# A change to a kernel

A Trainium2 kernel in raw Bass. Each change is traced through the code before it is run; then its result is given, and at the end why.

## The inputs

From the reference program:

~~~python
D_MODEL = 1024
BATCH = 1
SEQ = 512
DEPTH = 1
N_MIXERS = 2
N_ATTN_LAYERS = (DEPTH + N_MIXERS - 1) // N_MIXERS
N_FOURIER_LAYERS = DEPTH // N_MIXERS
N_DIFF_HEADS = 8
DIFF_HEAD_DIM = D_MODEL // N_DIFF_HEADS // 2
DIFF_V_DIM = 2 * DIFF_HEAD_DIM
Q_BLOCK = 128
N_FOURIER_GROUPS = 4
FOURIER_GROUP_DIM = D_MODEL // N_FOURIER_GROUPS
N_EXPERT_GROUPS = 4
EXPERTS_PER_GROUP = 4
N_EXPERTS = N_EXPERT_GROUPS * EXPERTS_PER_GROUP
EXPERT_TOP_K = 2
D_EXPERT = D_MODEL // 2
N_ADA = 6
ADA_INIT_SCALE = 0.5
EPS = 1e-6
DEPTH_2 = 2
N_ATTN_HEADS = 8
HEAD_DIM = D_MODEL // 16
ATTN_DIM = N_ATTN_HEADS * HEAD_DIM
FORGET_BIAS_MEAN = 3.0
POOL_WINDOWS = (2, 4, 8, 16)
N_POOL_GROUPS = len(POOL_WINDOWS)
POOL_GROUP_DIM = D_MODEL // 8
POOL_DIM = N_POOL_GROUPS * POOL_GROUP_DIM
EVEN_IN_DIM = 3 * ATTN_DIM + N_ATTN_HEADS + POOL_DIM
EVEN_MIX_DIM = ATTN_DIM + POOL_DIM
CONV_DIM = D_MODEL
CONV_WIDTH = 31
D_FF = 2816
FFN_CONV_WIDTH = 3
N_EVEN = (DEPTH_2 + 1) // 2
def setup_inputs(seed=0):
    out = dict(first_inputs(seed))
    for name, value in second_inputs(seed + 1).items():
        if name != "x":
            out[name + "_2"] = value
    return out
def setup_inputs(seed=0):
    import zlib
    import numpy as np
    out = dict(_drawn_inputs(seed))
    spreads = {}
    factors = {'norm_mix': 5.969,
     'norm_ffn': 4.306,
     'attn_lam_q1': 200.0,
     'attn_lam_k1': 53.16,
     'attn_lam_q2': 8.0,
     'attn_lam_k2': 8.0,
     'attn_subln': 6.316,
     'router_group_b': 8.0,
     'router_expert_b': 8.0,
     'even_q_norm_g_2': 6.118,
     'even_k_norm_g_2': 4.964,
     'odd_dw_b_2': 3.254,
     'odd_ln_b_2': 6.627,
     'ffn_conv_b_2': 3.172}
    for name, (base, spread) in spreads.items():
        noise = np.random.default_rng([zlib.crc32(name.encode()), seed]).standard_normal(out[name].shape)
        drawn = base * np.exp(spread * noise) if base else spread * noise
        out[name] = __import__('jax').numpy.asarray(drawn.astype(out[name].dtype))
    for name, factor in factors.items():
        out[name] = (out[name] * factor).astype(out[name].dtype)
    return out
~~~

## The kernel

This version passes the check below. Parts that the changes do not touch are left out, as marked.

~~~python
from contextlib import ExitStack
import concourse.bass as bass
from concourse import mybir
F32 = mybir.dt.float32
F32R = mybir.dt.float32r
I32 = mybir.dt.int32
U32 = mybir.dt.uint32
ALU = mybir.AluOpType
ACT = mybir.ActivationFunctionType
AX = mybir.AxisListType
P = 128
T = 512
NT = T // P
D = 1024
KC = D // P
H = 8
DH = 64
NE = 16
NG = 4
# ... lines 20 to 22 left out
FC = FF // P
WIN = (2, 4, 8, 16)
TAPS = 31
SLOTS = 4
AHEAD = 2
# ... lines 28 to 36 left out
POOL_TAPS = 9
# ... lines 38 to 40 left out
class Cols:
    def __init__(self, widths):
        self.at, self.n = {}, 0
        for name, w in widths:
            self.at[name] = (self.n, w)
            self.n += w
    def __getitem__(self, name):
# ... lines 48 to 54 stand in the diff
              ("q_norm", 1), ("k_norm", 1), ("pool_scale", NG), ("odd_norm", KC), ("dw_b", KC),
              ("ln_g", KC), ("ln_b", KC), ("dw_w", KC * TAPS), ("ffn_norm", 2 * KC),
              ("ffn_w", 2 * FC * 2 * 3), ("ffn_b", 2 * FC * 2)])
class Stream:
    def __init__(self, sem, name, src, raw, hi, lo):
# ... lines 60 to 63 left out
        self.used = sem(f"{name}_used")
# ... lines 65 to 70 left out
    def split_hi(self, act, i, c):
        s = c % SLOTS
        act.wait_ge(self.loaded[s], i * 16 + 16 * (c // SLOTS + 1))
        act.wait_ge(self.used, i * SLOTS + (c + 1))
        act.activation(self.hi[:, s, :], self.raw[:, s, :], ACT.Copy).then_inc(self.hi_done, 1)
    def split_lo(self, dve, i, c):
        s = c % SLOTS
        dve.wait_ge(self.hi_done, i * SLOTS + (c + 1))
        dve.tensor_tensor(self.lo[:, s, :], self.raw[:, s, :], self.hi[:, s, :].bitcast(F32),
                          ALU.subtract).then_inc(self.lo_done, 1)
    def ready(self, pe, i, c):
        pe.wait_ge(self.lo_done, i * SLOTS + (SLOTS + c + 1))
    def multiplied(self, eng, i, c):
        eng.wait_ge(self.used, i * SLOTS + (SLOTS + c + 1))
    def parts(self, c, k, n=P):
        s = c % SLOTS
        return self.hi[:, s, k * n:(k + 1) * n], self.lo[:, s, k * n:(k + 1) * n]
class ExpertStream:
    def __init__(self, sem, src, ring, hi, lo, loaded):
# ... lines 90 to 93 left out
        self.used = sem("m_used")
    def load(self, sp, base, i, c):
        sp.wait_ge(self.lo_done, base + (c + 1))
        sp.dma_start(self.ring[:, c], self.src[bass.ds(i, 1), c]).then_inc(self.loaded[c][0], 16)
    def split_hi(self, act, base, lap, c):
        loaded, before = self.loaded[c % RING]
        act.wait_ge(loaded, lap * 16 + (before + 16 * (c // RING + 1)))
        act.wait_ge(self.used, base + (c + 1))
        act.activation(self.hi[c % PARTS_M], self.ring[:, c % RING], ACT.Copy).then_inc(self.hi_done, 1)
    def split_lo(self, dve, base, c):
        dve.wait_ge(self.hi_done, base + (c + 1))
        dve.tensor_tensor(self.lo[c % PARTS_M], self.ring[:, c % RING], self.hi[c % PARTS_M].bitcast(F32),
                          ALU.subtract).then_inc(self.lo_done, 1)
    def ready(self, pe, base, c):
        pe.wait_ge(self.lo_done, base + (RING + c + 1))
    def multiplied(self, eng, base, c):
        eng.wait_ge(self.used, base + (PARTS_M + c + 1))
    def parts(self, c, k, n):
        return self.hi[c % PARTS_M][:, k * n:(k + 1) * n], self.lo[c % PARTS_M][:, k * n:(k + 1) * n]
def build(nc, a, out):
    ctx = ExitStack()
    with ctx:
        def sb(name, shape, dt=F32, stack=ctx):
            return stack.enter_context(nc.sbuf_tensor(name, shape, dt))
        def sem(name):
            return ctx.enter_context(nc.semaphore(name))
        const = sb("const", [P, CONST.n])
        param = sb("param", [P, PARAM.n])
        x = sb("x", [P, KC, T])
        with ExitStack() as st:
            h_hi = sb("h_hi", [P, KC, T], F32R, stack=st)
            h_lo = sb("h_lo", [P, KC, T], F32R, stack=st)
# ... lines 126 to 131 stand in the diff
        mod = sb("mod", [P, 6 * KC])
        scale1 = sb("scale1", [P, KC])
        scale2 = sb("scale2", [P, KC])
        cond = sb("cond", [P, KC])
        gain_e = sb("gain_e", [P, KC])
        scrap = sb("scrap", [P, 1])
        at_p = tmp
# ... lines 139 to 153 left out
        lam_prod = sb("lam_prod", [P, 2])
        lam_exp = sb("lam_exp", [P, 2])
        neg_lam = sb("neg_lam", [P, 2])
        subln = sb("subln", [P, 1])
        o_ssq = sb("o_ssq", [P, NT, H])
        o_std = sb("o_std", [P, NT, H])
# ... lines 160 to 177 stand in the diff
                qk_sq = sb("qk_sq", [P, KC, T], stack=st2)
            c_rows = sb("c_rows", [P, H, T], stack=st)
            v2 = sb("v2", [P, NT, T], stack=st)
            u2 = sb("u2", [P, NG, 16 + T], stack=st)
# ... lines 182 to 209 left out
        with ExitStack() as st:
# ... lines 211 to 235 left out
            m_lo = sb("m_lo", [P, PARTS_M - SLOTS, 1024], F32R, stack=st)
            e_x = [e_x0, sb("e_x1", [P, D], stack=st)]
            e_y = [e_y0, sb("e_y1", [P, D], stack=st)]
        h_dram = nc.dram_tensor("h_dram", (T, D), F32, kind="Internal").ap()
# ... lines 240 to 245 stand in the diff
        def PR(name, i=0, w=None):
            s = PARAM[name]
            return param[:, s] if w is None else param[:, s.start + i:s.start + i + w]
        def PR_at(name, i, per=1, off=0):
            s = PARAM[name]
            at = i * per + (s.start + off)
            return param[:, at:at + 1] if isinstance(i, int) else param[:, bass.ds(at, 1)]
        sa = Stream(sem, "a", a["w_a"], raw, w_hi, w_lo)
# ... lines 254 to 257 left out
        in_ada = [sem(f"in_ada{q}") for q in range(4)]
        fetched = [sem(f"fetched{s}") for s in range(2)]
# ... lines 260 to 264 left out
        ada_step, mod_cols, mod_done = sems("ada_step mod_cols mod_done")
        adb_step = sem("adb_step")
# ... lines 267 to 269 left out
        acc_free, v_out = sems("acc_free v_out")
        lam_step, lam_mm, lam_e = sems("lam_step lam_mm lam_e")
        hd_ready, s_ready, s_free, nm_ready, exp_ready = sems("hd_ready s_ready s_free nm_ready exp_ready")
        r_ready, c_ready, a1_ready, a_ready = sems("r_ready c_ready a1_ready a_ready")
        tr_ready, pt_ready, o_ready, o_copied, o_squared = sems("tr_ready pt_ready o_ready o_copied o_squared")
# ... lines 275 to 300 left out
        def _(sp):
            sp.dma_start(const[:], a["const"]).then_inc(in_const, 16)
# ... lines 303 to 305 left out
            for q in range(4):
                sp.dma_start(ada[:, q], a["ada_a"][q]).then_inc(in_ada[q], 16)
# ... lines 308 to 334 left out
        def _(act):
            norm = [0]
            def rms_square(n, j, k, ready=None, src=x, sem=x_new):
                if ready is not None:
                    act.wait_ge(sem, ready + j + 1)
# ... lines 340 to 343 left out
            def two_squares(ready):
                for j, k in enumerate(LAST_FIRST):
                    if j == KC - 2:
                        sqrt_table()
                    act.wait_ge(x_new, ready + j + 1)
                    for half in range(2):
                        act.wait_ge(sq_free, KC * 2 + 2 * j + half + 1)
                        act.activation(tmp[:, (2 * j + half) % 4], x[:, k], ACT.Square,
                                       scale=PR("norm_final", k, 1) if half else 1.0).then_inc(sq_done, 1)
            def sqrt_table():
                act.activation(scrap[:], C("one"), ACT.Sqrt)
            def rms_squares(n, ready=None, src=x, order=range(KC), sem=x_new):
                for j, k in enumerate(order):
                    rms_square(n, j, k, ready, src, sem)
# ... lines 358 to 363 left out
            def rms_std(n):
                act.wait_ge(sq_free, 4 + KC * (n + 1))
                act.activation(std, ps[:, SSQ, 0:P], ACT.Sqrt, bias=C("eps"), scale=1.0 / D).then_inc(std_done, 1)
            def hi_parts(at, bias=None):
                for k in range(KC):
                    act.wait_ge(t_done, at + k + 1)
                    if bias is None:
                        ins = act.activation(h_hi[:, k], tmp[:, k % 4], ACT.Copy)
                    else:
                        ins = act.activation(h_hi[:, k], tmp[:, k % 4], ACT.Identity, bias=bias(k))
                    ins.then_inc(hhi_done, 1)
            act.wait_ge(in_const, 48)
            act.activation(cond[:], PR("c"), ACT.Silu).then_inc(cond_done, 1)
            act.wait_ge(in_x, 16)
            rms_squares(0)
# ... lines 379 to 401 stand in the diff
                    act.activation(at_p[:, t % 2 * 2 + half], at_p[:, t % 2 * 2 + half], ACT.Exp,
                                   bias=at_nm[:, t % 2, half:half + 1],
                                   accum_out=at_sum[:, t % 2, half:half + 1]).then_inc(exp_ready, 1)
# ... lines 405 to 411 stand in the diff
                act.wait_ge(o_squared, i * 8 + (t + 1))
                act.activation(junk[:, t % 2], o[:, t % NT, bass.ds((i * 2 + t // NT) * P, P)], ACT.Square,
# ... lines 414 to 423 stand in the diff
            exps(0, 0)
            exps(0, 1)
            evict_turned(0, 0)
            with act.Fori(0, H // 2 - 1) as i:
# ... lines 428 to 430 left out
            act.activation(o_std[:], o_ssq[:], ACT.Sqrt, bias=C("eps"), scale=1.0 / P).then_inc(o_std_done, 1)
            for k in range(KC):
                act.wait_ge(o_tr, k + 1)
                act.activation(h_hi[:, k], ps[:, k % 4], ACT.Copy, scale=subln[:, 0:1]).then_inc(hhi_done, 1)
# ... lines 435 to 443 left out
            act.activation(r44[:, 1], r44[:, 0], ACT.Exp).then_inc(route_exp, 1)
            act.wait_ge(route_sel, 2)
            act.activation(r4[:, 9], r4[:, 8], ACT.Exp).then_inc(route_exp, 1)
            act.sem_inc(silu_done, 1)
            act.sem_inc(y_evicted, 1)
            act.wait_ge(rounds_done, 1)
            n_rounds = act.value_load(rounds[0:1, 0:1], min_val=1, max_val=NT)
            def expert_tokens_hi(n):
                act.wait_ge(e_turned, n + 3)
                act.activation(e_hi[:].rearrange("p (b k) c -> p b (k c)", b=2), ps[:, 0:2], ACT.Copy).then_inc(e_hi_done, 1)
# ... lines 454 to 457 left out
            def hidden_hi(n):
                act.wait_ge(hid_turned, n + 2)
                act.activation(hid_hi[:].rearrange("p f c -> p (f c)"), ps[:, 4], ACT.Copy).then_inc(hid_hi_done, 1)
            def evict_y(base, c, n, s):
                sm.multiplied(act, base, c)
                act.wait_ge(y_free, n + 1)
                act.activation(e_y[s][:].rearrange("p (b c) -> p b c", b=2), ps[:, 5:7], ACT.Copy).then_inc(y_evicted, 1)
# ... lines 465 to 496 left out
            act.activation(std, ps[:, SSQ, 0:P], ACT.Sqrt, bias=C("eps"), scale=1.0 / D).then_inc(std_done, 1)
            act.wait_ge(rms_step, 2)
            act.activation(std, rms_t[:, 1], ACT.Sqrt, bias=C("eps")).then_inc(std_done, 1)
            act.sem_inc(q2_done, 2)
            act.wait_ge(w2_in, 32)
            act.activation(wf_hi[:], w_f[:], ACT.Copy).then_inc(wf_hi_done, 1)
# ... lines 503 to 505 left out
            with act.Fori(0, 2) as i:
                for c in range(SLOTS):
                    sb_.split_hi(act, i, c + AHEAD)
                    sb_.multiplied(act, i, c)
                    act.activation(k2[:, bass.ds(i * SLOTS + c, 1)], ps[:, c % 2:c % 2 + 1], ACT.Copy).then_inc(q2_done, 1)
# ... lines 511 to 580 left out
            def ffn_act(f, n, t_at, i0, c0):
                rms_std(n)
                hi_parts(t_at)
                with act.Fori(0, 2 * FC // SLOTS) as it:
                    for c in range(SLOTS):
# ... lines 586 to 589 left out
                        act.activation(tmp[:, c], ps[:, c], ACT.Identity,
                                       scale=PR_at("ffn_w", it, 6, 3 * p + (f * 2 + val) * 3 * FC + 2),
                                       bias=PR_at("ffn_b", it, 2, p + (f * 2 + val) * FC)).then_inc(tap0, 1)
                        if val:
# ... lines 594 to 596 left out
                            act.activation(gv_hi[:, bass.ds(it * 2 + p, 1)], tmp[:, c:c + 1], ACT.Copy).then_inc(ghi_done, 1)
# ... lines 598 to 608 left out
            with act.Fori(0, KC // 2) as it:
                for c in range(SLOTS):
                    sb_.split_hi(act, it + 22, 2 + c + AHEAD)
                    if c % 2:
# ... lines 613 to 617 left out
                        for j in range(PE_TAPS):
                            act.activation(diag[:, p, j], C("ident"), ACT.Copy,
                                           scale=PR_at("dw_w", it, 2 * TAPS, p * TAPS + POOL_TAPS + j))\
                               .then_inc(diag_done, 1)
                        act.wait_ge(glu_done, it * 2 + (2 + p + 1))
                        act.activation(part[:, p], glu[:, p, 0:T], ACT.Copy,
                                       scale=PR_at("dw_w", it, 2 * TAPS, p * TAPS)).then_inc(prod_done, 1)
                        for j in range(1, POOL_TAPS):
                            n = p * (POOL_TAPS - 1) + j - 1
                            act.wait_ge(part_step, it * (2 * POOL_TAPS - 2) + (n + 1))
                            act.activation(prod[:, n % 4], glu[:, p, j:j + T], ACT.Copy,
                                           scale=PR_at("dw_w", it, 2 * TAPS, p * TAPS + j)).then_inc(prod_done, 1)
            rms_squares(7, ready=0, src=conv, sem=centred)
            rms_std(7)
            for k in range(KC):
                act.wait_ge(t_done, 5 * KC + k + 1)
                act.activation(act_out[:, k], tmp[:, k % 4], ACT.Silu, bias=PR("ln_b", k, 1)).then_inc(ln_silu, 1)
                act.wait_ge(ln_silu, k + 1)
                act.activation(h_hi[:, k], act_out[:, k], ACT.Copy).then_inc(hhi_done, 1)
# ... lines 637 to 639 left out
        def _(pe):
# ... lines 641 to 648 left out
            def spread(rows, bank):
                for t in range(NT):
                    last = pe.matmul(ps[:, bank, t * P:(t + 1) * P], C("pick", t * P, P), rows, start=True, stop=True,
                                     skip_group_check=True)
# ... lines 653 to 658 left out
            def parts_made(k, at):
                pe.wait_ge(hlo_done, at + k + 1)
            def product(dst, w, k, first, last, src_hi=None, src_lo=None):
                hi, lo = w
                a_hi = h_hi[:, k] if src_hi is None else src_hi
                a_lo = h_lo[:, k] if src_lo is None else src_lo
                pe.matmul(dst, hi, a_hi, start=first, stop=False, skip_group_check=True)
                pe.matmul(dst, hi, a_lo, start=False, stop=False, skip_group_check=True)
                return pe.matmul(dst, lo, a_hi, start=False, stop=last, skip_group_check=True)
            def product_t(dst, w, k, t, first, last):
                hi, lo = w
                tok = slice(t * P, (t + 1) * P)
                pe.matmul(dst, h_hi[:, k, tok], hi, start=first, stop=False, skip_group_check=True)
                pe.matmul(dst, h_lo[:, k, tok], hi, start=False, stop=False, skip_group_check=True)
                return pe.matmul(dst, h_hi[:, k, tok], lo, start=False, stop=last, skip_group_check=True)
            pe.sem_inc(sa.used, SLOTS)
            pe.sem_inc(sq_free, 4)
            pe.wait_ge(ones_done, 1)
            pe.wait_ge(in_const, 48)
            rms_sums(0)
            pe.wait_ge(ada_step, KC)
            for m in range(2 * KC):
# ... lines 681 to 717 stand in the diff
                    last = pe.matmul(ps[:, t % 2 * 2 + half], hd_qk[d, j, 0, q * P:(q + 1) * P], hd_qk[d, j, 1, :],
                                     start=True, stop=True, skip_group_check=True)
# ... lines 720 to 748 stand in the diff
            scores(0, 1)
            turn(0, 0)
            with pe.Fori(0, H // 2 - 1) as i:
                attention_pe(i, True)
# ... lines 753 to 760 left out
            for i in range(6, 8):
                for c in range(SLOTS):
# ... lines 763 to 770 left out
                    last.then_inc(sa.used, 1)
# ... lines 772 to 798 left out
            def turn_tokens(pair, n, s):
                pe.wait_ge(fetched[s], pair * 16 + (ADB_FETCHED + 16))
# ... lines 801 to 804 left out
            def expert_in(base, c0, bank):
                for b in range(4):
# ... lines 807 to 813 left out
                    last.then_inc(sm.used, 1)
# ... lines 815 to 820 left out
            def expert_down(base, c0, n):
                pe.wait_ge(hid_lo_done, n + 2)
                pe.wait_ge(y_evicted, n + 1)
                for f in range(FEC):
# ... lines 825 to 831 left out
                    last.then_inc(sm.used, 1)
# ... lines 833 to 849 left out
            with pe.Fori(0, n_rounds) as r:
                with pe.Fori(0, NE // 2) as m:
                    for s in range(2):
                        pe.wait_ge(onehot_done, r * NE + m * 2 + (s + 1))
                        for t in range(NT):
                            last = pe.matmul(ps[:, SSQ, bass.ds(m * 8 + s * 4, 4)], onehot[:, s, t],
                                             tok_table[:, t, bass.ds(m * 2 + s, 1)], start=(t == 0), stop=(t == NT - 1),
                                             skip_group_check=True)
# ... lines 858 to 876 left out
            for t in range(NT):
                pe.wait_ge(y_added, t + 1)
                for k in LAST_FIRST:
                    ins = pe.transpose(ps[:, k, t * P:(t + 1) * P], y_tok[:, 0, t, k * P:(k + 1) * P], C("ident"))
# ... lines 881 to 966 left out
            def g_scores(i, t):
# ... lines 968 to 974 left out
                pe.matmul(ps[:, t % 2, q * P:(q + 1) * P], C("ident"), C("causal"), start=False, stop=True,
                          skip_group_check=True).then_inc(g_s, 1)
# ... lines 977 to 1026 left out
            for g in range(NG):
# ... lines 1028 to 1030 left out
                pe.matmul(ps[:, 2 + g % 2], w_pool[:, g], win[:, g, 16:], start=True, stop=True,
                          skip_group_check=True).then_inc(pool_mm, 1)
# ... lines 1033 to 1073 left out
            def chunk_pair(it, first):
                for c in range(SLOTS):
# ... lines 1076 to 1081 left out
                    last.then_inc(sb_.used, 1)
# ... lines 1083 to 1086 left out
            pe.sem_inc(pe_taps, 2)
# ... lines 1088 to 1099 left out
        def _(dve):
            def rms_spread(n, mean=False):
                if mean:
                    dve.wait_ge(sq_free, 4 + KC * (n + 1))
                    dve.tensor_scalar(rstd, ps[:, SSQ, 0:P], 1.0 / D, None, ALU.mult).then_inc(rstd_done, 1)
# ... lines 1105 to 1107 left out
            def normalise(h_at, gain, bias=None):
# ... lines 1109 to 1111 left out
                def lo(k):
                    dve.wait_ge(hhi_done, h_at + k + 1)
                    if bias is None:
                        ins = dve.tensor_tensor(h_lo[:, k], tmp[:, k % 4], h_hi[:, k].bitcast(F32), ALU.subtract)
                    else:
                        ins = dve.scalar_tensor_tensor(out=h_lo[:, k], in0=tmp[:, k % 4], scalar=bias(k),
                                                       in1=h_hi[:, k].bitcast(F32), op0=ALU.add, op1=ALU.subtract)
                    ins.then_inc(hlo_done, 1)
# ... lines 1120 to 1125 left out
            dve.memset(ones[:], 1.0).then_inc(ones_done, 1)
            dve.sem_inc(sa.lo_done, SLOTS)
            dve.sem_inc(s_free, 2)
            dve.sem_inc(o_copied, 2)
# ... lines 1130 to 1134 left out
            for k in range(KC):
                dve.wait_ge(in_ada[k // 2], 16)
                if k == 0:
                    ins = dve.tensor_scalar(ada_acc[:], ada[:, 0, 0], cond[:, 0:1], None, ALU.mult)
                else:
                    dve.wait_ge(ada_step, k)
                    ins = dve.scalar_tensor_tensor(out=ada_acc[:], in0=ada[:, k // 2, k % 2], scalar=cond[:, k:k + 1],
                                                   in1=ada_acc[:], op0=ALU.mult, op1=ALU.add)
                ins.then_inc(ada_step, 1)
            rms_spread(0)
            dve.wait_ge(mod_cols, 1)
            dve.tensor_tensor(mod[:, 0:2 * KC], ps[:, SSQ, 16:16 + 2 * KC], PR("ada_b", 0, 2 * KC), ALU.add)\
               .then_inc(mod_done, 1)
            dve.wait_ge(mod_done, 1)
            dve.scalar_tensor_tensor(out=scale1[:], in0=mod[:, KC:2 * KC], scalar=1.0, in1=PR("norm_mix"),
                                     op0=ALU.add, op1=ALU.mult).then_inc(mod_done, 1)
            dve.wait_ge(mod_done, 2)
            dve.wait_ge(rb_done, 1)
# ... lines 1153 to 1177 stand in the diff
            dve.tensor_scalar(neg_lam[:, 1:2], neg_lam[:, 0:1], LAM_INIT, None, ALU.subtract).then_inc(lam_step, 1)
            dve.tensor_scalar(subln[:], PR("subln"), 1.0 - LAM_INIT, None, ALU.mult).then_inc(lam_step, 1)
# ... lines 1180 to 1186 stand in the diff
                for half in range(2):
                    last = dve.tensor_tensor_reduce(
                        out=at_p[:, t % 2 * 2 + half], in0=ps[:, t % 2 * 2 + half],
                        in1=hd_bias[:, t % 8 // NT, (NT - 1 - q) * P:(NT - 1 - q) * P + T], scale=1.0, scalar=-BIG,
                        op0=ALU.add, op1=ALU.max, accum_out=at_m[:, t % 2, half:half + 1])
                last.then_inc(s_free, 1)
                dve.wait_ge(s_free, i * 8 + (2 + t + 1))
                dve.tensor_scalar(at_nm[:, t % 2], at_m[:, t % 2], -1.0, None, ALU.mult).then_inc(nm_ready, 1)
            def combined(i, t):
# ... lines 1196 to 1199 left out
                dve.tensor_scalar(at_p[:, 2 * s], at_p[:, 2 * s], at_r[:, s, 0:1], None, ALU.mult).then_inc(a1_ready, 1)
                dve.tensor_scalar(at_c[:, s], at_r[:, s, 1:2], neg_lam[:, 1:2], None, ALU.mult).then_inc(c_ready, 1)
                dve.wait_ge(a1_ready, i * 8 + (t + 1))
                dve.wait_ge(c_ready, i * 8 + (t + 1))
                dve.scalar_tensor_tensor(out=at_p[:, 2 * s], in0=at_p[:, 2 * s + 1], scalar=at_c[:, s, 0:1],
# ... lines 1205 to 1218 stand in the diff
            combined(0, 0)
# ... lines 1220 to 1225 stand in the diff
            dve.wait_ge(o_copied, 2 + NT * H)
            for t in range(NT):
                ot = o[:, t].rearrange("p (h c) -> p h c", h=H)
                dve.tensor_tensor(ot, ot, o_r[:, t].unsqueeze(2).broadcast_to([P, H, P]), ALU.mult)\
# ... lines 1230 to 1242 left out
            dve.sem_inc(sm.lo_done, RING)
# ... lines 1244 to 1256 left out
            def link(ins):
                steps[0] += 1
                ins.then_inc(route, 1)
# ... lines 1260 to 1263 left out
            pri = over(C("pri"), 1, T4)
# ... lines 1265 to 1294 left out
            TE = [P, NT, NE]
            tok = over(C("tok"), 2, TE)
# ... lines 1297 to 1311 left out
            dve.tensor_scalar(iota_r[:], C("iota"), 1.0, None, ALU.add).then_inc(iota_done, 1)
# ... lines 1313 to 1556 left out
            dve.sem_inc(conv_done, 4)
            dve.sem_inc(glo_done, 2)
# ... lines 1559 to 1564 left out
            dve.sem_inc(glu_done, 2)
            def at(ap, q):
                return ap[:, q:q + 1] if isinstance(q, int) else ap[:, bass.ds(q, 1)]
            def taps_dve(it, p):
                q = it * 2 + p
                own, fresh = ps[:, 4 + p:5 + p], ps[:, RB:RB + 1]
                for n in range(DVE_TAPS):
# ... lines 1572 to 1576 left out
                    if n == 0:
                        ins = dve.tensor_scalar(fresh, src, w, PR_at("dw_b", it, 2, p), ALU.mult, ALU.add)
                    else:
# ... lines 1580 to 1583 left out
                        ins = dve.scalar_tensor_tensor(out=dst, in0=src, scalar=w, in1=acc, op0=ALU.mult, op1=ALU.add)
                    ins.then_inc(dve_tap, 1)
# ... lines 1586 to 1610 left out
            for k in range(KC):
                dve.tensor_tensor(conv[:, k], conv[:, k], ps[:, RB], ALU.subtract).then_inc(centred, 1)
            rms_spread(7)
            dve.wait_ge(rb_done, 8)
            for k in range(KC + 2):
                if k < KC:
                    if k >= 4:
                        dve.wait_ge(ln_silu, k - 3)
                    dve.scalar_tensor_tensor(out=tmp[:, k % 4], in0=conv[:, k], scalar=PR("ln_g", k, 1), in1=ps[:, RB],
# ... lines 1620 to 1623 left out
                       .then_inc(hlo_done, 1)
            add_projected(26, 2)
            ffn_dve(1, 8, 6 * KC + NG, 28, 2)
        @block.gpsimd
# ... lines 1628 to 1652 stand in the diff
            with pool.Fori(1, H // 2) as i:
                stage_head(i, 0)
                stage_head(i, 1)
            pool.sem_inc(idx_ready, 1)
            pool.sem_inc(y_free, 2)
# ... lines 1658 to 1665 left out
            def gather(r, e, s, copied):
# ... lines 1667 to 1671 left out
                pool.indirect_dma_start(e_x[s][:], None, h_dram, bass.IndirectOffsetOnAxis(ap=src_e[:, s:s + 1], axis=0),
                                        bounds_check=T - 1, oob_is_err=False).then_inc(fetched[s], 16)
# ... lines 1674 to 1706 left out
            def g_stage(i, j, wait=True):
# ... lines 1708 to 1710 left out
                one = (lambda ap, n: ap[:, n]) if isinstance(i, int) else (lambda ap, n: ap[:, bass.ds(n, 1)])
                pool.tensor_copy(hd2_qk[:, j, 0], one(k2, i)).then_inc(g_hd, 1)
                pool.tensor_copy(hd2_qk[:, j, 1], one(k2, i + KC // 2)).then_inc(g_hd, 1)
                pool.tensor_copy(hd2_v[:, j], v2[:, :, bass.ds(i * P, P)]).then_inc(g_hd, 1)
# ... lines 1715 to 1737 left out
            pool.sem_inc(part_done, 2)
            pool.sem_inc(part_step, 4)
# ... lines 1740 to 1748 left out
def columns(v):
    import numpy as np
    return np.ascontiguousarray(np.reshape(v, (-1, P)).T)
def constants():
    import numpy as np
    p = np.arange(P)[:, None]
    c = np.arange(P)[None, :]
    f = np.zeros((P, CONST.n), np.float32)
    f[:, CONST["ident"]] = p == c
    f[:, CONST["before"]] = p < c
    f[:, CONST["upto"]] = p <= c
    f[:, CONST["dist"]] = np.abs(p - (np.arange(2 * T - P)[None, :] - (T - P)))
# ... lines 1761 to 1767 stand in the diff
    f[:, CONST["eps"]] = EPS
    f[:, CONST["half"]] = (p // DH == np.arange(2)) / DH
    f[:, CONST["one"]] = 1.0
    f[:, CONST["pick"]] = np.repeat(p == 32 * np.arange(NT)[None, :], P, 1)
    return f
def by_columns(w):
    k, m = w.shape[0] // P, w.shape[1] // P
    return w.reshape(k, P, m, P).transpose(2, 1, 0, 3).reshape(m, P, k * P)
# ... lines 1776 to 1781 stand in the diff
    dn = [by_rows(down[e], D) for e in range(NE)]
    order = [gu[0]]
    for e in range(1, NE):
        order += [gu[e], dn[e - 1]]
    return np.concatenate(order + [dn[NE - 1]]).reshape(NE, RING, P, 1024)
def pairs(w, n):
    return by_columns(w).reshape(2, n, P, -1).transpose(1, 0, 2, 3).reshape(2 * n, P, -1)
def stream_b(g):
    import numpy as np
# ... lines 1791 to 1795 left out
def kernel(**inputs):
# ... lines 1797 to 1804 left out
    for name, key in (("c", "c"), ("ada_b", "ada_b"), ("norm_mix", "norm_mix"), ("norm_ffn", "norm_ffn"),
                      ("norm_final", "norm_final"), ("subln", "attn_subln"), ("even_norm", "even_norm_g_2"),
                      ("pool_scale", "even_pool_scale_2"), ("odd_norm", "odd_norm_g_2"), ("dw_b", "odd_dw_b_2"),
                      ("ln_g", "odd_ln_g_2"), ("ln_b", "odd_ln_b_2"), ("ffn_norm", "ffn_norm_g_2"),
                      ("ffn_b", "ffn_conv_b_2")):
# ... lines 1810 to 1815 left out
    put("k_norm", np.tile(g["even_k_norm_g_2"][0], 2)[:, None])
    put("dw_w", g["odd_dw_w_2"][0].reshape(TAPS, KC, P).transpose(2, 1, 0).reshape(P, -1))
    put("ffn_w", g["ffn_conv_w_2"].reshape(2, 3, 2 * FC, P).transpose(3, 0, 2, 1).reshape(P, -1))
    w_in = g["attn_w_in"][0]
    ada = g["ada_w"][0].reshape(KC, P, 6, D)
    arrays = {
        "const": constants(),
        "param": par,
        "x": np.ascontiguousarray(g["x"][0].T.reshape(KC, P, T).transpose(1, 0, 2)),
# ... lines 1825 to 1832 stand in the diff
        "w_m": expert_blocks(g["expert_w_gate"][0], g["expert_w_up"][0], g["expert_w_down"][0]),
        "w_pool": np.ascontiguousarray(g["even_w_pool_2"][0].transpose(1, 0, 2)),
        "w_f": np.ascontiguousarray(g["even_w_in_2"][0][:, 3 * T:3 * T + H].reshape(KC, P, H).transpose(1, 0, 2)),
# ... lines 1836 to 1845 left out
~~~

## The check

Each version is built for the chip and then run in the instruction-level simulator with its race detector on. The run must end, and the outputs must be finite and agree with the reference within bounds. A version can fail by a data race, a semaphore race, a deadlock, NaN or inf, wrong values, a read of memory that it has not written, or a refusal by the build. The simulator fills memory that was never written with NaN and refuses most reads of bytes that still belong to an earlier tile.

## Change 1, to the kernel above

~~~diff
--- before.py
+++ after.py
@@ -48,7 +48,7 @@
         a, w = self.at[name]
         return slice(a, a + w)
 CONST = Cols([("ident", P), ("before", P), ("upto", P), ("dist", 2 * T - P), ("causal", P),
-              ("iota", P), ("slope", H), ("qkscale", 2 * H), ("pri", NG), ("tok", NT),
+              ("iota", P), ("slope", H), ("pri", NG), ("tok", NT),
               ("invcount", NG * 16), ("eps", 1), ("half", 2), ("one", 1), ("pick", NT * P)])
 PARAM = Cols([("c", KC), ("ada_b", 6 * KC), ("norm_mix", KC), ("norm_ffn", KC), ("norm_final", KC),
               ("subln", 1), ("lam", 4), ("router_b", NG + NE), ("even_norm", KC), ("b_f", H),
@@ -126,6 +126,8 @@
             raw = sb("raw", [P, SLOTS, 1024], stack=st)
         ring = sb("ring", [P, RING, 1024])
         w_hi = sb("w_hi", [P, SLOTS, 1024], F32R)
+        with ExitStack() as st:
+            ada_acc = sb("ada_acc", [P, 2048], stack=st)
         w_lo = sb("w_lo", [P, SLOTS, 1024], F32R)
         tmp = sb("tmp", [P, 4, T])
         ones = sb("ones", [P, P])
@@ -160,18 +162,15 @@
         o_r = sb("o_r", [P, NT, H])
         with ExitStack() as st:
             ada = sb("ada", [P, 4, 2, 2048], stack=st)
-            ada_acc = sb("ada_acc", [P, 2048], stack=st)
         with ExitStack() as st:
-            qk = sb("qk", [P, 2 * H, T], stack=st)
             v = sb("v", [P, NT, D], stack=st)
-            with ExitStack() as st2:
-                adb = sb("adb", [P, 2, 2 * D], stack=st2)
-                adb_acc = sb("adb_acc", [P, 2, 2 * D], stack=st2)
             hd_qk = sb("hd_qk", [P, 2, 2, T], stack=st)
             hd_v = sb("hd_v", [P, 2, NT, P], stack=st)
             at_pt = sb("at_pt", [P, 2, NT, P], stack=st)
             o = sb("o", [P, NT, D], stack=st)
             hd_bias = sb("hd_bias", [P, 2, 2 * T - P], stack=st)
+            adb_acc = sb("adb_acc", [P, 2, 2 * D], stack=st)
+            adb = sb("adb", [P, 2, 2 * D], stack=st)
         with ExitStack() as st:
             k2 = sb("k2", [P, KC, T], stack=st)
             with ExitStack() as st2:
@@ -240,6 +239,7 @@
         y_dram = nc.dram_tensor("y_dram", (2 * T, D), F32, kind="Internal").ap()
         ps = ctx.enter_context(nc.psum_tensor("ps", [P, 8, T], F32))
         SSQ, RB = 7, 6
+        LAM_AT = T - 2
         def C(name, i=0, w=None):
             s = CONST[name]
             return const[:, s] if w is None else const[:, s.start + i:s.start + i + w]
@@ -379,23 +379,26 @@
             rms_std(0)
             sa.split_hi(act, 0, 0)
             sa.split_hi(act, 0, 1)
-            act.sem_inc(acc_free, 2)
             hi_parts(0, bias=lambda k: mod[:, k:k + 1])
-            with act.Fori(0, 2 * H // SLOTS) as i:
-                for c in range(SLOTS):
-                    sa.split_hi(act, i, c + AHEAD)
-                    sa.multiplied(act, i, c)
-                    act.activation(qk[:, bass.ds(i * SLOTS + c, 1)], ps[:, c % 2:c % 2 + 1], ACT.Copy,
-                                   scale=const[:, bass.ds(i * SLOTS + (c + CONST["qkscale"].start), 1)])\
-                       .then_inc(acc_free, 1)
-            for n in range(2):
-                for c in range(SLOTS):
-                    sa.split_hi(act, 4 + n, c + AHEAD)
-                sa.multiplied(act, 4 + n, SLOTS - 1)
+            def evict_v(n):
+                sa.multiplied(act, n, SLOTS - 1)
                 for t in range(NT):
-                    act.activation(v[:, t, n * T:(n + 1) * T], ps[:, 2 + t], ACT.Copy).then_inc(v_out, 1)
-            act.wait_ge(lam_mm, 1)
-            act.activation(lam_exp[:], ps[:, RB, 0:2], ACT.Exp).then_inc(lam_e, 1)
+                    act.activation(v[:, t, n * T:(n + 1) * T], ps[:, n * NT + t], ACT.Copy).then_inc(v_out, 1)
+            def evict_qk(i, c, j, key, bank):
+                sa.multiplied(act, i, c)
+                act.activation(hd_qk[:, j, key], ps[:, bank], ACT.Copy, scale=1.0 if key else DH ** -0.5)\
+                   .then_inc(acc_free, 1)
+            for c in range(2 * SLOTS + 3):
+                sa.split_hi(act, 0, c + AHEAD)
+                if c == SLOTS:
+                    evict_v(0)
+                if c == 2 * SLOTS:
+                    evict_v(1)
+                    act.wait_ge(lam_mm, 1)
+                    act.activation(lam_exp[:], ps[:, RB, LAM_AT:LAM_AT + 2], ACT.Exp).then_inc(lam_e, 1)
+                if c > 2 * SLOTS:
+                    evict_qk(0, c - 1, 0, c - 1 - 2 * SLOTS, c - 1 - 2 * SLOTS)
+            evict_qk(0, 2 * SLOTS + 2, 1, 0, SSQ)
             def exps(i, t):
                 for half in range(2):
                     act.wait_ge(nm_ready, i * 8 + (t + 1))
@@ -405,7 +408,7 @@
             def evict_turned(i, t):
                 act.wait_ge(tr_ready, i * 8 + (2 + t + 1))
                 act.wait_ge(o_ready, i * 8 + (t + 1))
-                act.activation(at_pt[:, t % 2], ps[:, 4 + t % 2].rearrange("p (k c) -> p k c", k=NT), ACT.Copy)\
+                act.activation(at_pt[:, t % 2], ps[:, 4].rearrange("p (k c) -> p k c", k=NT), ACT.Copy)\
                    .then_inc(pt_ready, 1)
             def squares_of_o(i, t):
                 act.wait_ge(o_copied, i * 8 + (2 + t + 1))
@@ -414,10 +417,15 @@
                                accum_out=o_ssq[:, t % NT, bass.ds(i * 2 + t // NT, 1)]).then_inc(o_squared, 1)
             def attention_act(i, more):
                 for t in range(8):
+                    projected = more or t < 2
+                    if more or t + 2 < 8:
+                        exps(i, t + 2)
+                    if projected and t % 2:
+                        evict_qk(i, 11 + t // 2, (1, 0, 0, 1)[t // 2], (1, 0, 1, 0)[t // 2], SSQ)
+                    if projected and not t % 2:
+                        sa.split_hi(act, i, 11 + t // 2 + AHEAD)
                     if more or t + 1 < 8:
                         evict_turned(i, t + 1)
-                    if more or t + 2 < 8:
-                        exps(i, t + 2)
                     squares_of_o(i, t)
             act.sem_inc(pt_ready, 2)
             act.sem_inc(o_squared, 2)
@@ -681,37 +689,46 @@
                 last = pe.matmul(ps[:, SSQ, 16 + m:17 + m], ada_acc[:, m * P:(m + 1) * P], ones[:, 0:1],
                                  start=True, stop=True, skip_group_check=True)
             last.then_inc(mod_cols, 1)
-            with pe.Fori(0, 2 * H // SLOTS) as i:
+            for n in range(2):
                 for c in range(SLOTS):
-                    sa.ready(pe, i, c)
-                    pe.wait_ge(acc_free, i * SLOTS + (c + 1))
-                    for k in range(KC):
-                        if c == 0:
-                            parts_made(k, 0)
-                        last = product(ps[:, c % 2], sa.parts(c, k), k, k == 0, k == KC - 1)
-                    last.then_inc(sa.used, 1)
-            for n in range(2):
-                if n:
-                    pe.wait_ge(v_out, NT)
-                for c in range(SLOTS):
-                    sa.ready(pe, 4 + n, c)
+                    sa.ready(pe, n, c)
                     for k in range(2):
+                        if n == 0:
+                            parts_made(2 * c + k, 0)
                         for t in range(NT):
-                            last = product_t(ps[:, 2 + t], sa.parts(c, k, T), 2 * c + k, t,
+                            last = product_t(ps[:, n * NT + t], sa.parts(c, k, T), 2 * c + k, t,
                                              c == 0 and k == 0, c == SLOTS - 1 and k == 1)
                     last.then_inc(sa.used, 1)
-            pe.wait_ge(adb_step, 2 * KC + 1)
-            for m in range(4 * KC):
-                last = pe.matmul(ps[:, SSQ, 16 + m:17 + m], adb_acc[:, m // (2 * KC), m % (2 * KC) * P:(m % (2 * KC) + 1) * P],
-                                 ones[:, 0:1], start=True, stop=True, skip_group_check=True)
-            last.then_inc(mod_cols, 1)
+            def qk_part(i, c, bank, half):
+                if half == 0:
+                    sa.ready(pe, i, c)
+                    if bank == SSQ:
+                        pe.wait_ge(acc_free, i * SLOTS + (c - 8))
+                for k in range(KC // 2 * half, KC // 2 * (half + 1)):
+                    last = product(ps[:, bank], sa.parts(c, k), k, k == 0, k == KC - 1)
+                if half:
+                    last.then_inc(sa.used, 1)
+            pe.wait_ge(v_out, NT)
+            for bank in range(2):
+                for half in range(2):
+                    qk_part(0, 2 * SLOTS + bank, bank, half)
+            pe.wait_ge(v_out, 2 * NT)
             pe.wait_ge(lam_step, 1)
-            pe.matmul(ps[:, RB, 0:2], ones[0:DH, :], lam_prod[0:DH, :], start=True, stop=True,
+            pe.matmul(ps[:, RB, LAM_AT:LAM_AT + 2], ones[0:DH, :], lam_prod[0:DH, :], start=True, stop=True,
                       skip_group_check=True).then_inc(lam_mm, 1)
+            for half in range(2):
+                qk_part(0, 2 * SLOTS + 2, SSQ, half)
+            def late_columns(m0):
+                for m in range(m0, m0 + 2 * KC):
+                    last = pe.matmul(ps[:, SSQ, 16 + m:17 + m],
+                                     adb_acc[:, m // (2 * KC), m % (2 * KC) * P:(m % (2 * KC) + 1) * P],
+                                     ones[:, 0:1], start=True, stop=True, skip_group_check=True)
+                if m0:
+                    last.then_inc(mod_cols, 1)
             def scores(i, t):
                 j, q = t % 8 // NT, t % NT
                 if q == 0:
-                    pe.wait_ge(hd_ready, i * 8 + 4 * (t // NT + 1))
+                    pe.wait_ge(acc_free, i * 4 + (2 * (t // NT) + 2))
                 pe.wait_ge(s_free, i * 8 + (t + 1))
                 for half in range(2):
                     d = slice(half * DH, (half + 1) * DH)
@@ -720,29 +737,35 @@
                 last.then_inc(s_ready, 1)
             def turn(i, t):
                 pe.wait_ge(a_ready, i * 8 + (t + 1))
-                pe.wait_ge(pt_ready, i * 8 + (t + 1))
+                pe.wait_ge(pt_ready, i * 8 + (t + 2))
                 for k in range(NT):
-                    last = pe.transpose(ps[:, 4 + t % 2, k * P:(k + 1) * P], at_p[:, t % 2 * 2, k * P:(k + 1) * P],
+                    last = pe.transpose(ps[:, 4, k * P:(k + 1) * P], at_p[:, t % 2 * 2, k * P:(k + 1) * P],
                                         C("ident"))
                 last.then_inc(tr_ready, 1)
             def values(i, t):
                 j = t // NT
+                if t % NT == 0:
+                    pe.wait_ge(hd_ready, i * 4 + 2 * (j + 1))
                 pe.wait_ge(pt_ready, i * 8 + (2 + t + 1))
                 pe.wait_ge(o_copied, i * 8 + (t + 1))
                 for k in range(NT):
-                    last = pe.matmul(ps[:, 6 + t % 2, 0:P], at_pt[:, t % 2, k], hd_v[:, j, k],
+                    last = pe.matmul(ps[:, 5 + t % 2, 0:P], at_pt[:, t % 2, k], hd_v[:, j, k],
                                      start=(k == 0), stop=(k == NT - 1), skip_group_check=True)
                 last.then_inc(o_ready, 1)
             def attention_pe(i, more):
                 for t in range(8):
                     if more or t + 2 < 8:
                         scores(i, t + 2)
+                    if more or t < 2:
+                        qk_part(i, 11 + t // 2, SSQ, t % 2)
                     if more or t + 1 < 8:
                         turn(i, t + 1)
                     values(i, t)
-            pe.wait_ge(v_out, 2 * NT)
-            pe.wait_ge(mod_done, 3)
-            pe.wait_ge(lam_e, 1)
+                    if not more and t in (4, 5):
+                        if t == 4:
+                            pe.wait_ge(acc_free, 2 * H)
+                            pe.wait_ge(adb_step, 2 * KC)
+                        late_columns(2 * KC * (t - 4))
             pe.sem_inc(tr_ready, 2)
             pe.sem_inc(o_ready, 2)
             scores(0, 0)
@@ -1153,25 +1176,22 @@
             normalise(0, lambda k: scale1[:, k:k + 1], bias=lambda k: mod[:, k:k + 1])
             for c in range(AHEAD):
                 sa.split_lo(dve, 0, c)
-            dve.memset(adb_acc[:], 0.0).then_inc(adb_step, 1)
-            for j in range(2):
-                with dve.Fori(0, 2) as i:
-                    for c in range(SLOTS):
-                        sa.split_lo(dve, i + 2 * j, c + AHEAD)
-                        dve.wait_ge(fetched[c % 2], i * 32 + (64 * j + 16 * (c // 2 + 1)))
-                        dve.wait_ge(adb_step, i * SLOTS + (KC * j + c + 1))
-                        dve.scalar_tensor_tensor(out=adb_acc[:, j], in0=adb[:, c % 2],
-                                                 scalar=cond[:, bass.ds(i * SLOTS + c, 1)], in1=adb_acc[:, j],
-                                                 op0=ALU.mult, op1=ALU.add).then_inc(adb_step, 1)
-            with dve.Fori(4, 6) as i:
-                for c in range(SLOTS):
-                    sa.split_lo(dve, i, c + AHEAD)
-            dve.wait_ge(mod_cols, 2)
-            dve.tensor_tensor(mod[:, 2 * KC:6 * KC], ps[:, SSQ, 16:16 + 4 * KC], PR("ada_b", 2 * KC, 4 * KC), ALU.add)\
-               .then_inc(mod_done, 1)
-            dve.wait_ge(mod_done, 3)
-            dve.scalar_tensor_tensor(out=scale2[:], in0=mod[:, 4 * KC:5 * KC], scalar=1.0, in1=PR("norm_ffn"),
-                                     op0=ALU.add, op1=ALU.mult).then_inc(mod_done, 1)
+            def late_row(n):
+                j, k = n // KC, n % KC
+                dve.wait_ge(fetched[n % 2], 16 * (n // 2 + 1))
+                if k == 0:
+                    ins = dve.tensor_scalar(adb_acc[:, j], adb[:, n % 2], cond[:, 0:1], None, ALU.mult)
+                else:
+                    dve.wait_ge(adb_step, n)
+                    ins = dve.scalar_tensor_tensor(out=adb_acc[:, j], in0=adb[:, n % 2], scalar=cond[:, k:k + 1],
+                                                   in1=adb_acc[:, j], op0=ALU.mult, op1=ALU.add)
+                ins.then_inc(adb_step, 1)
+            n = 0
+            for c in range(2 * SLOTS + 3):
+                sa.split_lo(dve, 0, c + AHEAD)
+                for _ in range(2 if c % 2 else 1):
+                    late_row(n)
+                    n += 1
             dve.wait_ge(lam_e, 1)
             dve.tensor_tensor(neg_lam[:, 0:1], lam_exp[:, 1:2], lam_exp[:, 0:1], ALU.subtract).then_inc(lam_step, 1)
             dve.wait_ge(lam_step, 3)
@@ -1180,7 +1200,7 @@
             dve.wait_ge(lam_step, 5)
             def biased(i, t):
                 q = t % NT
-                dve.wait_ge(hd_ready, i * 8 + 4 * (t // NT + 1))
+                dve.wait_ge(hd_ready, i * 4 + 2 * (t // NT + 1))
                 dve.wait_ge(s_ready, i * 8 + (t + 1))
                 dve.wait_ge(tr_ready, i * 8 + (t + 1))
                 dve.memset(carrier[:, t % 2:t % 2 + 1], 0.0)
@@ -1205,14 +1225,16 @@
                                          in1=at_p[:, 2 * s], op0=ALU.mult, op1=ALU.add).then_inc(a_ready, 1)
             def copy_o(i, t):
                 dve.wait_ge(o_ready, i * 8 + (2 + t + 1))
-                dve.tensor_copy(o[:, t % NT, bass.ds((i * 2 + t // NT) * P, P)], ps[:, 6 + t % 2, 0:P])\
+                dve.tensor_copy(o[:, t % NT, bass.ds((i * 2 + t // NT) * P, P)], ps[:, 5 + t % 2, 0:P])\
                    .then_inc(o_copied, 1)
             def attention_dve(i, more):
                 for t in range(8):
+                    if more or t + 2 < 8:
+                        biased(i, t + 2)
                     if more or t + 1 < 8:
                         combined(i, t + 1)
-                    if more or t + 2 < 8:
-                        biased(i, t + 2)
+                    if (more or t < 2) and not t % 2:
+                        sa.split_lo(dve, i, 11 + t // 2 + AHEAD)
                     copy_o(i, t)
             biased(0, 0)
             biased(0, 1)
@@ -1220,6 +1242,12 @@
             with dve.Fori(0, H // 2 - 1) as i:
                 attention_dve(i, True)
             attention_dve(H // 2 - 1, False)
+            dve.wait_ge(mod_cols, 2)
+            dve.tensor_tensor(mod[:, 2 * KC:6 * KC], ps[:, SSQ, 16:16 + 4 * KC], PR("ada_b", 2 * KC, 4 * KC), ALU.add)\
+               .then_inc(mod_done, 1)
+            dve.wait_ge(mod_done, 3)
+            dve.scalar_tensor_tensor(out=scale2[:], in0=mod[:, 4 * KC:5 * KC], scalar=1.0, in1=PR("norm_ffn"),
+                                     op0=ALU.add, op1=ALU.mult).then_inc(mod_done, 1)
             dve.wait_ge(o_std_done, 1)
             dve.reciprocal(o_r[:], o_std[:]).then_inc(o_r_done, 1)
             dve.wait_ge(o_r_done, 1)
@@ -1628,25 +1656,19 @@
         def _(pool):
             def settle(slot):
                 return pool.tensor_tensor(pool_carrier[:, slot:slot + 1], C("one"), C("one"), ALU.mult)
-            pool.wait_ge(ada_step, KC)
-            pool.wait_ge(mod_cols, 1)
+            pool.wait_ge(in_ada[3], 16)
             for n in range(2 * KC):
                 if n >= 2:
-                    pool.wait_ge(adb_step, n)
+                    pool.wait_ge(adb_step, n - 1)
                 pool.dma_start(adb[:, n % 2], a["ada_b4"][n]).then_inc(fetched[n % 2], 16)
             def stage_head(i, j, wait=True):
                 h = i * 2 + j
                 if wait:
                     pool.wait_ge(o_ready, i * 8 + (2 + 4 * (j - 1)))
-                one = (lambda ap, n: ap[:, n]) if isinstance(i, int) else (lambda ap, n: ap[:, bass.ds(n, 1)])
-                pool.tensor_copy(hd_qk[:, j, 0], one(qk, h)).then_inc(hd_ready, 1)
-                pool.tensor_copy(hd_qk[:, j, 1], one(qk, h + H)).then_inc(hd_ready, 1)
                 pool.tensor_copy(hd_v[:, j], v[:, :, bass.ds(h * P, P)]).then_inc(hd_ready, 1)
                 pool.tensor_tensor(hd_bias[:, j], C("dist"),
                                    const[:, bass.ds(h + CONST["slope"].start, 1)].broadcast_to([P, 2 * T - P]),
                                    ALU.mult).then_inc(hd_ready, 1)
-            pool.wait_ge(adb_step, 2 * KC + 1)
-            pool.wait_ge(acc_free, 2 + 2 * H)
             pool.wait_ge(v_out, 2 * NT)
             stage_head(0, 0, wait=False)
             stage_head(0, 1, wait=False)
@@ -1761,7 +1783,6 @@
     f[:, CONST["causal"]] = np.where(c <= p, 0.0, -BIG)
     f[:, CONST["iota"]] = c
     f[:, CONST["slope"]] = -2.0 ** (-8.0 * np.arange(1, H + 1) / H)
-    f[:, CONST["qkscale"]] = np.repeat([DH ** -0.5, 1.0], H)
     f[:, CONST["pri"]] = NG - np.arange(NG)
     f[:, CONST["tok"]] = p + P * np.arange(NT)
     f[:, CONST["invcount"]] = np.concatenate([1.0 / np.minimum(np.arange(1, 17), w) for w in WIN])
@@ -1776,6 +1797,9 @@
 def by_rows(w, n):
     r = 1024 // n
     return w.reshape(-1, r, P, n).transpose(0, 2, 1, 3).reshape(-1, P, 1024)
+def by_heads(q, k):
+    import numpy as np
+    return np.stack([by_columns(q), by_columns(k)], 1).reshape(2 * H, P, -1)
 def expert_blocks(gate, up, down):
     import numpy as np
     gu = [np.concatenate([by_rows(gate[e], FE), by_rows(up[e], FE)]) for e in range(NE)]
@@ -1825,8 +1849,8 @@
         "ada_a": np.ascontiguousarray(ada[:, :, 0:2].reshape(4, 2, P, 2 * D).transpose(0, 2, 1, 3)),
         "ada_b4": np.ascontiguousarray(ada[:, :, 2:6].reshape(KC, P, 2, 2 * D).transpose(2, 0, 1, 3)
                                        .reshape(2 * KC, P, 2 * D)),
-        "w_a": np.concatenate([by_columns(w_in[:, :2 * D]), by_rows(w_in[:, 2 * D:2 * D + T], T),
-                               by_rows(w_in[:, 2 * D + T:], T), by_columns(g["attn_w_out"][0])])
+        "w_a": np.concatenate([by_rows(w_in[:, 2 * D:2 * D + T], T), by_rows(w_in[:, 2 * D + T:], T),
+                               by_heads(w_in[:, :D], w_in[:, D:2 * D]), by_columns(g["attn_w_out"][0])])
                  .reshape(-1, SLOTS, P, 1024),
         "w_r": np.concatenate([g["router_group_w"][0], g["router_expert_w"][0].reshape(D, NE)], 1)
                  .reshape(KC, P, NG + NE).transpose(1, 0, 2).copy(),
~~~

### Trace

**Step 1. The hunks in order.**
- CONST loses `qkscale` (16 columns).
- `ada_acc` moves under `w_lo`.
- `qk` is deleted. `adb_acc` and `adb` become full members of the attention region.
- `LAM_AT = 510`.
- ACT: `evict_v` takes banks 0-3 then 4-7. `evict_qk` writes `hd_qk` and increments `acc_free`. `sem_inc(acc_free, 2)` is gone. `evict_turned` reads bank 4. The loop gets a new order.
- PE: V comes first, then q/k chunks in banks 0, 1 and SSQ, then `late_columns`. `turn` uses bank 4, `values` banks 5/6.
- DVE: `late_row`, `biased` before `combined`, `split_lo` inside attention, and `mod`/`scale2` after attention.
- Pool: an earlier `adb` start, two `hd_ready` increments per head.
- Host: `by_heads`, `w_a` order.

**Step 2. Do the overlays fit and stay apart?** In KiB, the region was qk 32 + v 16 + 39 = 87. It is now v 0-16, hd_qk 16-24, hd_v 24-28, at_pt 28-32, o 32-48, hd_bias 48-55, adb_acc 55-71, adb 71-87. The extent is equal. `ada` covers 0-64, so the early DMAs into `adb` miss it. `adb_acc` overlaps `ada[:, 3]`, but `late_row(0)` follows DVE's `wait_ge(mod_cols, 1)`, which PE raises after `ada_step` 8. `ada_acc` (8 KiB) is slots 0 and 1 of `w_lo`. The first `split_lo` is also behind `mod_cols` 1, so the PE reads are finished.

**Step 3. Does the weight order match?** `by_rows(.., T)` gives 4 + 4 chunks, `by_heads` 16, output 8: total 32. Chunk 8 is q0, 9 k0, 10 q1, 11 k1, 12 q2. In trip i, t//2 = 0..3 handles chunks 11..14 (+4i): k of head 1, then q, k, q of the next heads. The tuples give (j,key) = (1,1), (0,0), (0,1), (1,0). These agree, and q alone is scaled by `DH ** -0.5`.

**Step 4. V phase.** With n=0, c=0, `ready` needs `lo_done` 5, and `parts_made(2 * c + k, 0)` covers parts 0..7. With n=1 PE overwrites RB and SSQ. Could DVE still be reading RB? PE has seen `hlo_done` 8, which lies behind all the normalise reads. The SSQ read into `mod` is older still on DVE. `evict_v(0)` waits `used` 8, `evict_v(1)` waits 12: chunks 3 and 7. Chunks 8 and 9 reuse banks 0 and 1 after `v_out` 4.

**Step 5. Prologue deadlock?** ACT at c=2 splits chunk 4 and needs chunk 0 multiplied, whose parts exist. At c=8 it splits 10 (needs chunk 6), evicts V1, then waits `lam_mm`. PE reaches that after chunks 8 and 9, split at c=6 and 7, and after `v_out` 8. DVE waits only for `hi_done` and fetched rows. Chunk 10 waits `acc_free` 0+(10-8)=2, met at ACT's c=10. All advance. `lam_prod`'s writers are in lines left out. PE's `lam_step` wait is kept, and PE has passed `ada_step` 8.

**Step 6. Late rows.** Six even c give 6 rows, five odd give 10: 16. Row n waits fetched 16·(n//2+1). Pool reloads slot n%2 after `adb_step` n-1, the completion of row n-2. Rows 0 and 8 start their halves with `tensor_scalar`, so dropping the memset leaves nothing unwritten.

**Step 7. Stream inside attention.** In trip i=0, t=0 splits 13 (needs 9 multiplied), t=2 splits 14 (needs 10), t=4 splits 15 (11, done at t=1), t=6 splits 16 (12, done at t=3). Chunk 16 waits loaded 16·5 on slot 0, its fifth load. PE uses 13 at t=4, 14 at t=6. The last trip splits 25 and multiplies 23. Chunk 24 was split at i=2, t=6. The projection thus begins two ahead, as `for i in range(6, 8)` expects.

**Step 8. Are q and k overwritten early?** Chunk 12 lands in `hd_qk[:, 0, 0]` after PE's t=3 half, issued after `scores(i, 5)`. Head-0 scores end at t=3. Chunk 14 finishes at t=7, after score 7 was issued at t=5. For reads, scores 4 needs `acc_free` 4 (chunk 11), scores 8 needs 6 (chunks 12, 13).

**Step 9. PSUM.** The SSQ accumulation spans two t, but turns use bank 4, values 5/6 and scores 0-3, so no `start` clears its bits. The next chunk waits for its eviction. `turn(t)` waits `pt_ready` t+2, which is eviction of t-1 with the initial 2. `values` waits for `copy_o(t-2)`. With the `lam_e` wait removed, can value 1 hit ACT's RB read? Chunk 10's `acc_free` wait follows that read in ACT's FIFO.

**Step 10. One middle trip, t=3.** PE issues scores 5 (`s_free` from biased 3), chunk 12's second half, turn 4, values 3. DVE runs biased 5 (needs turn 3, already issued at t=2), then combined 4 (needs exps 4 from ACT's t=2), then copy 3. ACT runs exps 5, evict chunk 12, evict_turned 4, squares 3. Each need is earlier in the same trip or in the previous one. The at_p slot is guarded by `tr_ready`. Biased 5 overwrites `at_nm` slot 1 after combined 3 consumed exps 3.

**Step 11. Pool.** Initial heads give `hd_ready` 4. Values j wait 2(j+1), biased 8 waits 6. At i=1 j=0 the restage waits `o_ready` 6, values 0..3 finished. j=1 waits 10, all eight.

**Step 12. Late columns and what follows.** At the last trip t=4, PE waits `acc_free` 16, exactly 3+13 evictions, and `adb_step` 16. Each column is a single matmul, so cleared bits cost nothing. DVE reads them after `mod_cols` 2, before scaling `o`. Later PE work needs scaled `o`, so SSQ is not reused early. `o` now lies at 32-48 rather than 64-80. Writers of later tenants of these bytes are in left-out lines; no printed line shows an early one.

**Step 13. Forecast.** No printed line yields a fault. The riskiest new access is the SSQ accumulator shared by q/k chunks and late columns, closed by `pe.wait_ge(acc_free, i * SLOTS + (c - 8))` and `pe.wait_ge(acc_free, 2 * H)`. What remains is the moved `o` against unseen preloads. A pass is expected.

Verdict before the run: it passes the check (chance of passing: 80 in 100).

### Result

The version passed the check. It also gave the right result on a Trainium2 chip.

## Why change 1 passed

A near version failed with a data race:

~~~text
PsumBankConflict: PSUM bank conflict (core 0): DVE READ(ps) and the earlier PE WRITE(ps) both use PSUM bank 6, partitions 0-31, and nothing orders them: the earlier instruction is PE instruction #981 and engine DVE is only synchronized with PE instructions through #977.
Prior Instruction I-3375 :  PE Matmult out=[dt.float32@ps_set+3200:[[4096, 128], [1, 128]]] in=[dt.float32@hd_v_set+896:[[1024, 128], [1, 128]], dt.float32@at_pt_set+896:[[1024, 128], [1, 128]]] start_tensor_calc=False stop_tensor_calc=True tile_size=(128, 128) tile_position=(0, 0)  update:S[o_ready]++1
[cut]
~~~

From that version to this one:

~~~diff
--- before.py
+++ after.py
@@ -409,5 +409,5 @@
                 act.wait_ge(tr_ready, i * 8 + (2 + t + 1))
                 act.wait_ge(o_ready, i * 8 + (t + 1))
-                act.activation(at_pt[:, t % 2], ps[:, 4 + t % 2].rearrange("p (k c) -> p k c", k=NT), ACT.Copy)\
+                act.activation(at_pt[:, t % 2], ps[:, 4].rearrange("p (k c) -> p k c", k=NT), ACT.Copy)\
                    .then_inc(pt_ready, 1)
             def squares_of_o(i, t):
@@ -738,7 +738,7 @@
             def turn(i, t):
                 pe.wait_ge(a_ready, i * 8 + (t + 1))
-                pe.wait_ge(pt_ready, i * 8 + (t + 1))
+                pe.wait_ge(pt_ready, i * 8 + (t + 2))
                 for k in range(NT):
-                    last = pe.transpose(ps[:, 4 + t % 2, k * P:(k + 1) * P], at_p[:, t % 2 * 2, k * P:(k + 1) * P],
+                    last = pe.transpose(ps[:, 4, k * P:(k + 1) * P], at_p[:, t % 2 * 2, k * P:(k + 1) * P],
                                         C("ident"))
                 last.then_inc(tr_ready, 1)
@@ -750,5 +750,5 @@
                 pe.wait_ge(o_copied, i * 8 + (t + 1))
                 for k in range(NT):
-                    last = pe.matmul(ps[:, RB, t % 2 * P:(t % 2 + 1) * P], at_pt[:, t % 2, k], hd_v[:, j, k],
+                    last = pe.matmul(ps[:, 5 + t % 2, 0:P], at_pt[:, t % 2, k], hd_v[:, j, k],
                                      start=(k == 0), stop=(k == NT - 1), skip_group_check=True)
                 last.then_inc(o_ready, 1)
@@ -1226,5 +1226,5 @@
             def copy_o(i, t):
                 dve.wait_ge(o_ready, i * 8 + (2 + t + 1))
-                dve.tensor_copy(o[:, t % NT, bass.ds((i * 2 + t // NT) * P, P)], ps[:, RB, t % 2 * P:(t % 2 + 1) * P])\
+                dve.tensor_copy(o[:, t % NT, bass.ds((i * 2 + t // NT) * P, P)], ps[:, 5 + t % 2, 0:P])\
                    .then_inc(o_copied, 1)
             def attention_dve(i, more):
~~~

The tightest place is the pair `values` and `copy_o`. `values(i, t)` waits `o_copied` at `i * 8 + (t + 1)`. With the starting `dve.sem_inc(o_copied, 2)`, that proves only `copy_o(t-2)`. That wait alone lets PE write result t while DVE still reads result t-1. Where `turn(i, t + 1)` runs before `values(i, t)`, its `a_ready` wait covers `copy_o(t-1)`, because DVE issues `combined(i, t + 1)` after it. At t=7 of the last trip there is no such turn, so nothing orders the pair. The code keeps the two apart with `ps[:, 5 + t % 2, 0:P]`: neighbours lie in banks 5 and 6, and the bank reused at t was emptied by `copy_o(t-2)`.

The near version put both parities in bank RB, 128 columns apart. Its message shows this: `ps_set+3200` is 6·512 + 128, an odd t, and `hd_v_set+896` is j=1, k=3, so t is 5 or 7. The `a_ready` wait of turn 6 excludes 5, and the four instructions from #977 to #981 fit `values(7)` directly after `values(6)` in the last trip. The message does not print the DVE read, but `copy_o` is the only printed DVE read of bank 6 during attention, so it is `copy_o(6)`. The Trainium skill's PSUM page states the rule: two engines on one bank and quadrant collide even at disjoint columns.

Bank 5 is free because turns now share bank 4 alone. That needs the stronger wait: `pt_ready` at `t + 2`, less the starting 2, proves that ACT has evicted turn t-1. The old `t + 1` proved only t-2; using it with one turn bank is not run.

The trace in hindsight. Step 9 decided it: values in banks 5/6, each behind `copy_o(t-2)`, and turn t behind the eviction of t-1. It did not ask about the neighbour, `copy_o(t-1)` beside `values(t)`, which is unordered at t=7 of the last trip; different banks close that.

Step 5 is false in "DVE waits only for hi_done and fetched rows": in the same loop `late_row` also has `dve.wait_ge(adb_step, n)` for k above 0. DVE's own previous row satisfies it, so the conclusion of no deadlock stands.

Steps 5 and 12 rested on left-out lines: the writers of `lam_prod`, the later use of SSQ and the later tenants of the bytes where `o` now lies. The pass settles those doubts for the simulator, and the separate chip run gave the right result.

To carry over. When a change packs PSUM results into fewer banks, check each wait against the neighbouring iteration still being read, by bank and quadrant rather than by column; a wait that reaches back two iterations does not by itself protect neighbouring iterations that share a bank and quadrant.
